# A change to a kernel

A Trainium2 kernel in Tile for eight cores. Each change is traced through the code before it is run; then its result is given, and at the end why.

## The inputs

From the reference program:

~~~python
D_MODEL = 1024
BATCH = 1
SEQ = 512
DEPTH = 1
GRID_W = 64
CTX_LEN = 256
EPS = 1e-6
ROPE_THETA = 10000.0
V_HEAD_DIM = 128
QK_NOPE_DIM = 128
QK_ROPE_DIM = 64
Q_LORA_RANK = 256
KV_LORA_RANK = 256
MLA_HEADS = D_MODEL // (2 * V_HEAD_DIM)
MLA_WIDTH = MLA_HEADS * V_HEAD_DIM
QK_HEAD_DIM = QK_NOPE_DIM + QK_ROPE_DIM
Q_BLOCK = 128
HGRN_KEY_DIM = 128
HGRN_VAL_DIM = 128
HGRN_HEADS = D_MODEL // (2 * HGRN_VAL_DIM)
HGRN_WIDTH = HGRN_HEADS * HGRN_KEY_DIM
CHUNK = 64
MIX_WIDTH = MLA_WIDTH + HGRN_HEADS * HGRN_VAL_DIM
IN_SIZES = (Q_LORA_RANK, KV_LORA_RANK, QK_ROPE_DIM,
            HGRN_WIDTH, HGRN_WIDTH, HGRN_WIDTH, HGRN_WIDTH, HGRN_WIDTH)
IN_COLS = sum(IN_SIZES)
D_FF = -(-8 * D_MODEL // (3 * 256)) * 256
kernel_name = "hymba_mla_hgrn2_dit_block"
_drawn_inputs = setup_float32
def setup_float32(seed: int = 0) -> dict:
    key = jax.random.key(0)
    ks = jax.random.split(key, 24)
    def nrm(k, shape, scale):
        return jax.random.normal(k, shape, jnp.float32) * scale
    def gain(k, shape):
        return 1.0 + nrm(k, shape, 0.05)
    return {
        "x": nrm(ks[0], (BATCH, SEQ, D_MODEL), 1.0),
        "c": nrm(ks[1], (BATCH, D_MODEL), 1.0),
        "ctx": nrm(ks[2], (BATCH, CTX_LEN, D_MODEL), 1.0),
        "c_ctx": nrm(ks[3], (D_MODEL,), 1.0),
        "w_mod": nrm(ks[4], (DEPTH, D_MODEL, 6 * D_MODEL), 0.5 * D_MODEL ** -0.5),
        "b_mod": nrm(ks[5], (DEPTH, 6 * D_MODEL), 0.02),
        "g_norm_mix": gain(ks[6], (DEPTH, D_MODEL)),
        "g_norm_ffn": gain(ks[7], (DEPTH, D_MODEL)),
        "w_in": nrm(ks[8], (DEPTH, D_MODEL, IN_COLS), D_MODEL ** -0.5),
        "g_q_norm": gain(ks[9], (DEPTH, Q_LORA_RANK)),
        "w_uq": nrm(ks[10], (DEPTH, Q_LORA_RANK, MLA_HEADS * QK_HEAD_DIM), Q_LORA_RANK ** -0.5),
        "g_kv_norm": gain(ks[11], (DEPTH, KV_LORA_RANK)),
        "w_ukv": nrm(ks[12], (DEPTH, KV_LORA_RANK, MLA_HEADS * (QK_NOPE_DIM + V_HEAD_DIM)), KV_LORA_RANK ** -0.5),
        "lb_fwd": nrm(ks[13], (DEPTH + 1, HGRN_WIDTH), 0.1),
        "lb_bwd": nrm(ks[14], (DEPTH + 1, HGRN_WIDTH), 0.1),
        "g_hgrn_norm": gain(ks[15], (DEPTH, HGRN_VAL_DIM)),
        "w_out": nrm(ks[16], (DEPTH, MIX_WIDTH, D_MODEL), MIX_WIDTH ** -0.5),
        "w_gate": nrm(ks[17], (DEPTH, D_MODEL, D_FF), D_MODEL ** -0.5),
        "w_up": nrm(ks[18], (DEPTH, D_MODEL, D_FF), D_MODEL ** -0.5),
        "w_down": nrm(ks[19], (DEPTH, D_FF, D_MODEL), D_FF ** -0.5),
        "g_final": gain(ks[20], (D_MODEL,)),
    }
def setup_float32(seed=0):
    import zlib
    import numpy as np
    out = dict(_drawn_inputs(seed))
    spreads = {}
    factors = {'ctx': 5.502,
     'c_ctx': 2.919,
     'g_norm_mix': 3.839,
     'g_norm_ffn': 3.576,
     'g_q_norm': 8.0,
     'w_uq': 3.214,
     'g_kv_norm': 8.0,
     'lb_fwd': 7.306,
     'lb_bwd': 7.534,
     'g_hgrn_norm': 7.772}
    for name, (base, spread) in spreads.items():
        noise = np.random.default_rng([zlib.crc32(name.encode()), seed]).standard_normal(out[name].shape)
        drawn = base * np.exp(spread * noise) if base else spread * noise
        out[name] = __import__('jax').numpy.asarray(drawn.astype(out[name].dtype))
    for name, factor in factors.items():
        out[name] = (out[name] * factor).astype(out[name].dtype)
    return out
def setup_inputs():
    return {k: jnp.asarray(v).astype(jnp.bfloat16) for k, v in setup_float32(0).items()}
~~~

## The kernel

This version passes the check below. Parts that the changes do not touch are left out, as marked.

~~~python
import numpy as np
import concourse.bass as bass
from concourse import mybir
from concourse.masks import make_identity
AF = mybir.ActivationFunctionType
ALU = mybir.AluOpType
AX = mybir.AxisListType
BF = mybir.dt.bfloat16
H16 = mybir.dt.float16
F32 = mybir.dt.float32
G8 = [list(range(8))]
CORES = ("core_a", "core_b", "hbm")
PAIRS = ("core_a", "core_b")
def input_shard_spec():
    return {
        "x": (None, PAIRS, None),
        "ctx": (None, PAIRS, None),
        "c": (None, CORES),
        "c_ctx": (CORES,),
        "w_mod": (None, CORES, None),
        "w_gate": (None, None, CORES),
        "w_up": (None, None, CORES),
        "w_down": (None, CORES, None),
    }
# ... lines 25 to 55 left out
def kernel(tc, ins, outs):
    nc = tc.nc
    E = mybir.EngineType
    with tc.manual_schedule(engines={E.SP, E.PE, E.Activation, E.DVE, E.Pool}):
        _kernel(tc, nc, ins, outs)
def _kernel(tc, nc, ins, outs):
    V, A, P, T, SP = nc.vector, nc.scalar, nc.gpsimd, nc.tensor, nc.sync
    x, ctx = ins["x"][0], ins["ctx"][0]
    w_mod, w_in = ins["w_mod"][0], ins["w_in"][0]
    def after(inst, *deps):
        for dep in deps:
            if dep is not None:
                tc.add_manual_dep(
                    inst.ins, dep.ins.name,
                    mybir.DependencyInfo(mybir.DependencyClass.Sync, mybir.DependencyReason.DATA),
                    reason="load order")
        return inst
    with tc.sbuf_pool(name="sb", bufs=1) as sb, tc.psum_pool(name="ps", bufs=1) as psp:
        TAGS = {"wo": "wh", "fa": "wh", "wga": "wml", "wup": "wm1", "wdn": "msgh", "yr00": "rcvh", "yr01": "rcv",
                "yp00": "wm2", "yp01": "wg", "yp10": "xl", "yr10": "msg", "yr11": "xsq", "fx": "hf"}
        def S(shape, dt, name):
            if name in TAGS.values():
                return sb.tile(shape, dt, name=name, tag=name)
            return sb.tile(shape, dt, name=name, tag=TAGS[name]) if name in TAGS else sb.tile(shape, dt, name=name)
        def P1(name, dt=F32):
            return psp.tile([128, 512 if dt == F32 else 1024], dt, name=name, tag="s", bufs=4)
        def P2(name, tag):
            return psp.tile([128, 1024], F32, name=name, tag=tag)
# ... lines 84 to 94 left out
        V.memset(wsrc[:], 0.0)
        def warm(n):
            junk = P1(f"warm{len(warms)}")
            warms.append(junk)
            for _ in range(n):
                T.matmul(junk[:], wsrc[:, 0:128], wsrc[:], start=True, stop=True)
        warms = []
        WARM1 = 7
        with tc.collective(replica_groups=G8, shared_outs=[t if isinstance(t, bass.AP) else t[:] for t in first], sems=len(first)) as cc:
            sems = iter(cc.sems)
            def gather(out, src, pattern, op="repeat"):
                sem = next(sems)
                inc = cc.remote_dma_broadcast_einops(out, src, remote_sem=sem, **{op: pattern})
                trig = cc.last_trigger
                cc.wait_inc(sem, inc, acquire=[out])
                return trig
# ... lines 111 to 128 left out
            wh = S([128, 4, 8, 256], BF, "wh")
            SP.dma_start(out=wh[:, 0, 0:2], in_=w_in_k[:, 0:2, bass.ds(jj * -1536 + 2112, 256)])
            def load_wh(i):
                return SP.dma_start(out=wh[:, i], in_=w_in_k[:, :, bass.ds(jj * -1536 + (2112 + 256 * i), 256)])
            ident = S([128, 128], BF, "ident")
            make_identity(nc, ident[:])
# ... lines 135 to 162 left out
            V.tensor_tensor(cs[:], cb[:], ce[:], ALU.mult)
            warm(WARM1)
            pm = P1("pm")
            for j in range(16):
                T.matmul(pm[:, 2 * j:2 * j + 2], wm1[:, 128 * j:128 * j + 128], cs[:], start=True, stop=True)
            warm(2)
            psv = P1("psv", BF)
            T.transpose(psv[:, 0:56], sv[0:56, :], ident[0:56, 0:56])
            mown = S([128, 32], F32, "mown")
            mown_done = V.tensor_copy(mown[:], pm[:, 0:32])
            gather(mall[:], mown[:], "R p q -> S p R q")
            tab = S([128, 294], F32, "tab")
            wml = S([128, 8, 576], BF, "wml")
            SP.dma_start(out=wml[:, 0:1, :], in_=w_in_k[:, 0:1, 0:576])
            after(SP.dma_start(out=wh[:, 0, 2:8], in_=w_in_k[:, 2:8, bass.ds(jj * -1536 + 2112, 256)]), mown_done)
            load_wh(1)
            SP.dma_start(out=sv[77:79, :], in_=ins["lb_fwd"][0:2, bass.ds(hd * 128, 128)])
            SP.dma_start(out=sv[79:81, :], in_=ins["lb_bwd"][0:2, bass.ds(hd * 128, 128)])
            load_wh(2)
            SP.dma_start(out=sv[56:64, :], in_=ins["g_norm_ffn"][0].rearrange("(k p) -> k p", p=128))
            SP.dma_start(out=sv[64:72, :], in_=ins["g_final"].rearrange("(k p) -> k p", p=128))
            load_wh(3)
            SP.dma_start(out=sv[72:74, :], in_=ins["g_q_norm"][0].rearrange("(k p) -> k p", p=128))
            SP.dma_start(out=sv[74:76, :], in_=ins["g_kv_norm"][0].rearrange("(k p) -> k p", p=128))
            SP.dma_start(out=wml[:, 1:4, :], in_=w_in_k[:, 1:4, 0:576])
            SP.dma_start(out=sv[76:77, :], in_=ins["g_hgrn_norm"][0:1, :])
            SP.dma_start(out=tab[:], in_=table[bass.ds(pid, 1), :, :].rearrange("o p f -> (o p) f"))
            SP.dma_start(out=wml[:, 4:8, :], in_=w_in_k[:, 4:8, 0:576])
            cosq, sinq = tab[:, 0:64], tab[:, 64:128]
            kcos, mask = tab[:, 128:224], tab[:, 224:288]
            sgn, nsgn, dsel, ndsel, dm1, omd = (tab[:, 288 + i:289 + i] for i in range(6))
            ms1 = S([128, 16, 2], F32, "ms1")
            shm, scm = ms1[:, 0:8, :], ms1[:, 8:16, :]
            am = S([128, 8, 2], F32, "am")
            bT = S([128, 56], F32, "bT")
            def modulation_scalars():
                V.tensor_reduce(ms1[:].rearrange("p j v -> p (j v)"), mall[:].rearrange("p r q -> p q r"), AX.X, ALU.add)
                V.tensor_copy(bT[:], psv[:, 0:56])
                V.tensor_tensor(ms1[:], ms1[:], bT[:, 0:16].unsqueeze(2).to_broadcast([128, 16, 2]), ALU.add)
                V.scalar_tensor_tensor(am[:], scm, 1.0, bT[:, 48:56].unsqueeze(2).to_broadcast([128, 8, 2]),
                                       ALU.add, ALU.mult)
            warm(3)
            xsq = S([128, 1024], BF, "xsq")
            xst = S([128, 2, 3], F32, "xst")
# ... lines 207 to 216 left out
            for v, (n, xs) in enumerate(((128, xl), (64, xc))):
# ... lines 218 to 221 left out
                if v == 1:
                    modulation_scalars()
                    V.tensor_tensor(hf[:, 0:4, 0:128], pxv[0], am[:, 0:4, 0:1].to_broadcast([128, 4, 128]), ALU.mult)
                    warm(2)
                V.tensor_scalar(dg[0:n, v, 0:n], ident[0:n, 0:n], xst[0:n, v, 2:3], None, ALU.mult)
                for k in range(8):
# ... lines 228 to 236 left out
            hm = S([128, 8, 96], H16, "hm")
            A.activation(hm[:, :, 0:64], h[:, :, bass.ds(pp * 64, 64)], AF.Copy)
            A.activation(hm[:, :, 64:96], h[:, :, bass.ds(pp * 32 + 128, 32)], AF.Copy)
            wkp = S([128, 8, 64], BF, "wkp")
            def rope_columns(kk):
                src = wml[:, kk, 512:576]
                for b in range(2):
                    P.tensor_copy(wkp[:, kk].rearrange("p k (a b c) -> p k a b c", a=2, b=2)[:, :, :, b],
                                  src.rearrange("p k (a b c) -> p k a b c", a=2, b=2)[:, :, :, 1 - b])
            gT = S([128, 25], F32, "gT")
            g2T, gfT, ghT = gT[:, 0:8], gT[:, 8:16], gT[:, 20:21]
            lb = S([128, 3], F32, "lb")
            def small_vectors():
                psv2 = P1("psv2", BF)
                T.transpose(psv2[:, 0:81], sv[0:81, :], ident[0:81, 0:81])
                V.tensor_copy(gT[:], psv2[:, 56:81])
                lbt = S([128, 6], F32, "lbt")
                V.tensor_tensor(lbt[:, 0:2], gT[:, 22:25:2], gT[:, 21:24:2], ALU.subtract)
                V.tensor_tensor(lbt[:, 2:3], lbt[:, 1:2], lbt[:, 0:1], ALU.subtract)
                V.scalar_tensor_tensor(lbt[:, 3:4], lbt[:, 2:3], dsel, lbt[:, 0:1], ALU.mult, ALU.add)
                V.tensor_scalar(lbt[:, 3:4], lbt[:, 3:4], 80.0, None, ALU.min)
                A.activation(lbt[:, 4:5], lbt[:, 3:4], AF.Exp)
                V.tensor_scalar(lbt[:, 4:5], lbt[:, 4:5], 1.0, None, ALU.add)
                V.reciprocal(lb[:, 0:1], lbt[:, 4:5])
                V.tensor_scalar(lb[:, 1:2], lb[:, 0:1], -1.0, 1.0, ALU.mult, ALU.add)
                V.tensor_scalar(lb[:, 2:3], lb[:, 0:1], 1.0, -1.0, ALU.mult, ALU.add)
            msgh = S([128, 2, 8, 192], H16, "msgh")
            def evacuate(eng, kind, head, n, src):
                dst = msgh[:, kind].rearrange("p (x h) c -> p x h c", x=2)[:, :, head:head + n, :]
                src = src.unsqueeze(1).to_broadcast([128, 2, n, 192])
                if eng == "A":
                    return A.activation(dst, src, AF.Copy)
                return V.tensor_copy(dst, src)
            def project(ph, c, t0, t1, ks, count, todo):
                for k in ks:
                    for b in range(2):
                        T.matmul(ph[:, 192 * b + t0:192 * b + t1], wh[:, c, k, 128 * b:128 * b + 128],
                                 h[:, k, t0:t1], start=(count == 0), stop=(count == todo - 1))
                        count += 1
# ... lines 276 to 283 left out
                if c == 1:
                    gather(rcvh[:, 0], msgh[:, 0], "R p S c -> S p R c", op="rearrange")
                    rope_columns(slice(0, 4))
            for b in range(2):
                ph = P1(f"ph3{b}")
                for k in range(8):
                    T.matmul(ph[:, 0:192], wh[:, 3, k, 128 * b:128 * b + 128], h[:, k, :],
                             start=(k == 0), stop=(k == 7))
                hg_last = evacuate("VA"[b], 1, 2 + b, 1, ph[:, 0:192].unsqueeze(1))
            hg_send = gather(rcvh[:, 1], msgh[:, 1], "R p S c -> S p R c", op="rearrange")
            rope_columns(slice(4, 8))
            small_vectors()
            wuq = S([128, 2, 768], BF, "wuq")
            after(SP.dma_start(out=wuq[:], in_=ins["w_uq"][0].rearrange("(k p) c -> p k c", p=128)), hg_last)
            wukv = S([128, 2, 1024], BF, "wukv")
            wukv_src = ins["w_ukv"][0].rearrange("(k p) c -> p k c", p=128)
            SP.dma_start(out=wukv[:, :, 0:512], in_=wukv_src[:, :, 0:512])
            SP.dma_start(out=wukv[:, :, 512:1024], in_=wukv_src[:, :, 512:1024])
            wg = S([128, 8, 512], BF, "wg")
            wm2 = S([128, 4096], BF, "wm2")
            for i in range(2):
                SP.dma_start(out=wg[:, 4 * i:4 * i + 4], in_=w_in_k[:, 4 * i:4 * i + 4, 1600:2112])
            xo = S([64, 1024], BF, "xo")
            SP.dma_start(out=xo[:], in_=x[bass.ds(jj * 64, 64), :])
            SP.dma_start(out=wm2[:, 0:2048], in_=w_mod[:, 2048:4096])
            pl = P1("pl")
# ... lines 310 to 329 left out
            fx = S([128, 768], F32, "fx")
            sg = S([128, 768], F32, "sg")
            lgp = S([128, 776], F32, "lgp")
            P.memset(lgp[:, 0:1], 0.0)
            kk_ = S([128, 768], BF, "kk_")
            pieces = (slice(0, 384), slice(384, 768))
            def raw_gates():
                for t0, c0, n, tt in ((0, 0, 128, slice(0, 3)), (384, 0, 128, slice(3, 4)), (512, 128, 64, slice(0, 4))):
                    nt = tt.stop - tt.start
                    V.tensor_scalar(fx[:, t0:t0 + nt * n].rearrange("p (t c) -> p t c", t=nt),
                                    rg[:, bass.ds(dv, 1), tt, c0:c0 + n].rearrange("p o t c -> p (o t) c"), -44.0, None, ALU.max)
            lnf = S([128, 768], F32, "lnf")
            def gates(pc):
                if pc.start:
                    A.activation(fx[:, pc], fx[:, pc], AF.Exp, scale=-1.0)
                A.activation(lgp[:, 1 + pc.start:1 + pc.stop], fx[:, pc], AF.Ln, scale=lb[:, 0:1], bias=1.0)
                A.activation(lnf[:, pc], fx[:, pc], AF.Ln, bias=1.0)
            def keys(pc):
                A.activation(sg[:, pc], lnf[:, pc], AF.Exp, scale=-1.0)
            c31 = fb[:, 11:20]
            c31m = S([128, 9], F32, "c31m")
# ... lines 351 to 360 left out
                def logs():
                    eng.tensor_tensor(lgp[:, o + 1:o + 385], lgp[:, o + 1:o + 385], lnf[:, pc], ALU.subtract)
                def sums():
                    V.tensor_reduce(c31[:, cl], chunks[:, 0:nl, 0:32], AX.X, ALU.add)
                    V.tensor_copy(lg63[:, cl], chunks[:, 0:nl, 63])
                    V.tensor_scalar(c31m[:, cr], c31[:, cr], ndsel, None, ALU.mult)
                def firsts():
                    V.scalar_tensor_tensor(chunks[:, :, 0], c31[:, cr], dm1, chunks[:, :, 0], ALU.mult, ALU.add)
                    V.scalar_tensor_tensor(before[:, :, 0], before[:, :, 0], omd, c31m[:, cr], ALU.mult, ALU.add)
                def scan():
                    V.tensor_tensor_scan(erf[:, pc], rm[:, pc], lgp[:, bass.ds(dv * -1 + (o + 1), 384)], 0.0,
                                         ALU.mult, ALU.add)
# ... lines 373 to 375 left out
            pvt = psp.tile([128, 2048], H16, name="pvt", tag="d1")
# ... lines 377 to 413 left out
            def keys_mla(heads):
                for hh in heads:
                    for kt in range(2):
                        T.matmul(pk[:, 96 * hh:96 * hh + 96], wukv[:, kt, 256 * hh:256 * hh + 128],
                                 l[:, 128 + 96 * kt:224 + 96 * kt], start=(kt == 0), stop=(kt == 1))
# ... lines 419 to 423 left out
            for hh in range(4):
                for kt in range(2):
                    T.matmul(pq[:, 64 * hh:64 * hh + 64], wuq[:, kt, 192 * hh:192 * hh + 128],
                             l[:, 64 * kt:64 * kt + 64], start=(kt == 0), stop=(kt == 1))
            for sw in range(2):
                for hh in range(4):
                    c0 = 256 * sw + 64 * hh
                    for kt in range(2):
                        T.matmul(pqr[0:64, c0:c0 + 64], wqp[:, kt, hh] if sw else wuq[:, kt, 192 * hh + 128:192 * hh + 192],
                                 l[:, 64 * kt:64 * kt + 64], start=(kt == 0), stop=(kt == 1))
            pkv = pk[:, 0:384].rearrange("p (h t) -> p h t", h=4)
# ... lines 435 to 452 left out
            V.tensor_tensor(qt2[:], pqr[0:64, 256:512].rearrange("p (a t) -> p a t", a=4),
                            sinq[0:64].unsqueeze(1).to_broadcast([64, 4, 64]), ALU.mult)
            qv1 = qt1[:].rearrange("p h (f x i) -> p h f x i", f=2, x=2)
            qv2 = qt2[:].rearrange("p h (f x i) -> p h f x i", f=2, x=2)
            for xx in range(2):
                q_last = (V, P)[xx].tensor_tensor(msg[0:64, 4 * xx:4 * xx + 4, 128:160].rearrange("p h (f i) -> p h f i", f=2),
                                         qv1[:, :, :, xx, :], qv2[:, :, :, xx, :], ALU.add)
            qk_send = gather(rcv[:], msg[:], "R p S c -> S p R c", op="rearrange")
            keys(pieces[1])
            identf = S([128, 128], F32, "identf")
            def pool_late():
                P.tensor_scalar(kk_[:, 0:384], sg[:, 0:384], lb[:, 2:3], lb[:, 1:2], ALU.mult, ALU.add)
                P.tensor_copy(vmsg[0:96, 4:8, :], vmsg[0:96, 0:4, :])
                P.tensor_copy(identf[:], ident[:])
                v_send = gather(vr[:], vmsg[:], "R p S c -> S p R c", op="rearrange")
                return v_send
            wo = S([128, 8, 1024], BF, "wo")
            wo_src = ins["w_out"][0].rearrange("(k p) c -> p k c", p=128)
            after(SP.dma_start(out=wm2[:, 2048:4096], in_=w_mod[:, 4096:6144]), q_last)
            for i in (2, 3, 0):
                SP.dma_start(out=wo[:, 2 * i:2 * i + 2, :], in_=wo_src[:, 2 * i:2 * i + 2, :])
            vh = S([128, 8, 128], H16, "vh")
            pg = P1("pg")
            for hh in range(4):
                for k in range(8):
# ... lines 478 to 481 left out
            def scores(qt):
                psS = P2(f"psS{qt}", "d0")
                qn = qsb[:, 0, qt].rearrange("p r i -> p (r i)")
                qp = qsb[:, 1, qt].rearrange("p r i -> p (r i)")
                for b in range(2):
                    T.matmul(psS[:, 512 * b:512 * b + 384], qn, rcv[:, 4 * b:4 * b + 4, 32:128], start=True, stop=False)
                for b in range(2):
                    T.matmul(psS[:, 512 * b:512 * b + 384], qp[0:64, :], rcv[0:64, 4 * b:4 * b + 4, 160:256],
                             start=False, stop=True)
                return psS
            v_send = pool_late()
            sums1()
            firsts1()
            scan1()
            A.activation(vh[0:64, 4:8].rearrange("p j c -> p (j c)"), pvt[0:64, 512:1024], AF.Copy)
            gx = S([128, 256], F32, "gx")
            gc = S([128, 256], F32, "gc")
            A.activation(gc[:], pg[:, 0:256], AF.Relu, bias=c44[:])
            V.tensor_tensor(bct[:], erf[:, 767:768], omd, ALU.mult)
            A.activation(ek[:, 512:768], erf[:, 512:768], AF.Exp, scale=nsgn, bias=bct[:])
            A.activation(ek[:, 384:512], erf[:, 384:512], AF.Exp, scale=nsgn)
            A.activation(eq[:], erf[:, 0:512], AF.Exp, scale=sgn)
            V.tensor_copy(fb[:, 21:29], e63)
            V.tensor_tensor(fb[:, 1:9], e63, lg63[:], ALU.add)
            F = S([128, 8], F32, "F")
            V.tensor_tensor(F[:], fb[:, bass.ds(dv * -10 + 11, 8)], fb[:, bass.ds(dv * -8 + 20, 8)], ALU.add)
            V.tensor_scalar(kk_[:, 384:768], sg[:, 384:768], lb[:, 2:3], lb[:, 1:2], ALU.mult, ALU.add)
            V.tensor_copy(vh[:, 0:4].rearrange("p j c -> p (j c)"), pvt[:, 0:512])
            warm(4)
            V.tensor_tensor(kd[:, 512:768], kk_[:, 512:768], ek[:, 512:768], ALU.mult)
            V.tensor_tensor(kd[:, 0:512], kk_[:, 0:512], ek[:, 0:512], ALU.mult)
            V.tensor_tensor(qd[:].rearrange("p (t c) -> p t c", t=4), rq[:, :, 0:128],
                            eq[:].rearrange("p (t c) -> p t c", t=4), ALU.mult)
            V.tensor_copy(qsb[:, 0], rcv[:, :, 0:32].rearrange("p r (f i) -> p f r i", f=2))
            V.tensor_copy(qsb[:, 1], rcv[:, :, 128:160].rearrange("p r (f i) -> p f r i", f=2))
            V.tensor_tensor(kc[:], kd[:, 0:512], kk_[:, 0:512], ALU.min)
            pktc, pkt = P1("pktc", BF), P1("pkt", BF)
            for c in range(4):
                T.transpose(pktc[0:64, 128 * c:128 * c + 128], kd[:, 512 + 64 * c:576 + 64 * c], ident[:])
# ... lines 521 to 528 left out
            def ds_off(c):
                return (c % 2) * 512 + (c // 2) * 128
            pdc, pdl = P1("pdc"), P2("pdl", "d1")
            for c in range(4):
# ... lines 533 to 549 left out
            def softmax_max(qt, psS):
                sv_ = psS[:].rearrange("p (b c) -> p b c", b=2)[:, :, 0:384]
                mx = S([128, 4], F32, f"mx{qt}")
                V.tensor_reduce(mx[:, 0:1], sv_, AX.XY, ALU.max)
                V.tensor_scalar(mx[:, 1:2], mx[:, 0:1], -scale, None, ALU.mult)
                return mx, S([128, 768], H16, f"pe{qt}")
            def softmax_exp(sm, psS):
                mx, pe = sm
                sv_ = psS[:].rearrange("p (b c) -> p b c", b=2)[:, :, 0:384]
                A.activation(pe[:].rearrange("p (b c) -> p b c", b=2), sv_, AF.Exp, scale=scale, bias=mx[:, 1:2],
                             accum_out=mx[:, 2:3])
            def weights(qt, mx):
                V.reciprocal(mx[:, 3:4], mx[:, 2:3])
                dq = S([128, 128], H16, f"dq{qt}")
                V.tensor_scalar(dq[:], ident[:], mx[:, 3:4], None, ALU.mult)
                return dq
            def probs(qt, pe, dq):
                ppt = [P1(f"ppt{qt}{b}") for b in range(2)]
                for r in range(8):
                    T.matmul(ppt[r // 4][0:96, 128 * (r % 4):128 * (r % 4) + 128], pe[:, 96 * r:96 * r + 96],
                             dq[:], start=True, stop=True)
                return S([96, 8, 128], H16, f"pT{qt}"), ppt
            def out_mla(qt, pT):
                po = P1(f"po{qt}")
                for r in range(8):
                    T.matmul(po[:, 0:128], vr[0:96, r, :], pT[:, r, :], start=(r == 0), stop=(r == 7))
                return po
            def send_mla(qt, po):
                oms = S([128, 8, 16], BF, f"oms{qt}")
                evacuated = A.activation(oms[:].rearrange("p r t -> p (r t)"), po[:, 0:128], AF.Copy)
                return evacuated, gather(omr[qt][:], oms[:], "R p S c -> S p R c", op="rearrange")
            def evac(eng, pT, ppt, b):
                dst, src = pT[:, 4 * b:4 * b + 4, :].rearrange("p r c -> p (r c)"), ppt[b][0:96, :]
                if eng is A:
                    A.activation(dst, src, AF.Copy)
                else:
                    V.tensor_copy(dst, src)
            st = [S([128, 128], F32, f"st{i}") for i in range(8)]
            us, us25 = S([128, 8 * 128], BF, "us"), S([128, 2 * 128], BF, "us25")
            def chain(i):
                V.scalar_tensor_tensor(st[i + 1][:], st[i][:], F[:, bass.ds(dv * (7 - 2 * i) + i, 1)],
                                       pdl[:, bass.ds(dv * (ds_off(7 - i) - ds_off(i)) + ds_off(i), 128)],
                                       ALU.mult, ALU.add)
            def chunk_state(i):
                if i in (2, 5):
                    s = i // 3
                    P.tensor_scalar(us25[:, bass.ds(dp * (128 * (1 - 2 * s)) + 128 * s, 128)], st[i][:],
                                    F[:, bass.ds(dp * (7 - 2 * i) + i, 1)], None, ALU.mult)
                else:
                    A.activation(us[:, bass.ds(da * (128 * (7 - 2 * i)) + 128 * i, 128)], st[i][:], AF.Copy,
                                 scale=F[:, bass.ds(da * (7 - 2 * i) + i, 1)])
            pxr = P1("pxr", BF)
            for k in range(8):
# ... lines 603 to 614 left out
            def max_piece(b, q):
                V.tensor_reduce(mx0[:, 4 + 2 * b + q:5 + 2 * b + q], psS0[:, 512 * b + 192 * q:512 * b + 192 * q + 192],
                                AX.X, ALU.max)
# ... lines 618 to 642 left out
            for c in range(8):
                u = us25[:, 128 * (c // 3):128 * (c // 3) + 128] if c in (2, 5) else us[:, 128 * c:128 * c + 128]
                T.matmul(poh[c % 2][:, 64 * (c // 2):64 * (c // 2) + 64], u,
                         qd[:, 64 * c:64 * c + 64], start=False, stop=(c // 2 == 3))
            warm(1)
            pT0, ppt0 = probs(0, sm0[1], dq0)
            psS1 = scores(1)
            ohs = S([128, 4, 2, 64], BF, "ohs")
            A.activation(ohs[:, :, 0, :], poh[0][:, 0:256].rearrange("p (c t) -> p c t", t=64), AF.Copy)
            ohs_v = V.tensor_copy(ohs[:, :, 1, :], poh[1][:, 0:256].rearrange("p (c t) -> p c t", t=64))
            oh_send = gather(ohr[:], ohs[:].rearrange("p c e t -> p (c e) t"), "R p S c -> S p R c", op="rearrange")
            evac(A, pT0, ppt0, 0)
            evac(V, pT0, ppt0, 1)
            po0 = out_mla(0, pT0)
            warm(1)
            osum = S([128, 4, 64], F32, "osum")
            ohv = ohr[:].rearrange("p (d h) t -> p d h t", d=2)
            V.tensor_tensor(osum[:], ohv[:, 0], ohv[:, 1], ALU.add)
            osf = osum[:].rearrange("p h t -> p (h t)")
            osq = S([128, 256], BF, "osq")
            A.activation(osq[:], osf, AF.Square)
            oms0, om_send0 = send_mla(0, po0)
            sm1 = softmax_max(1, psS1)
            pso = P1("pso")
            T.matmul(pso[:, 0:256], ones[:], osq[:], start=True, stop=True)
            warm(4)
            orr = S([128, 256], F32, "orr")
            A.activation(orr[:], pso[:, 0:256], AF.Ln, scale=1.0 / 128, bias=eps[:])
            A.activation(orr[:], orr[:], AF.Exp, scale=-0.5)
            softmax_exp(sm1, psS1)
            og = S([128, 256], F32, "og")
            V.scalar_tensor_tensor(og[:], osf, ghT, gs[:], ALU.mult, ALU.mult)
            yh = S([128, 4, 64], BF, "yh")
            V.tensor_tensor(yh[:].rearrange("p h t -> p (h t)"), og[:], orr[:], ALU.mult)
            def bcf(v, n=32):
                return v.unsqueeze(2).to_broadcast([128, v.shape[1], n])
            ms2 = S([128, 32], F32, "ms2")
            gt1, sh2, sc2, gt2 = (ms2[:, 8 * i:8 * i + 8] for i in range(4))
# ... lines 681 to 691 left out
            wga = S([128, 8, 352], BF, "wga")
            wga_src = ins["w_gate"][0].rearrange("(k p) c -> p k c", p=128)
            for i in (1,):
                after(SP.dma_start(out=wo[:, 2 * i:2 * i + 2, :], in_=wo_src[:, 2 * i:2 * i + 2, :]), ohs_v)
            SP.dma_start(out=wga[:, 0:4], in_=wga_src[:, 0:4])
            after(SP.dma_start(out=wga[:, 4:8], in_=wga_src[:, 4:8]), oms0)
            wup = S([128, 8, 352], BF, "wup")
            wup_src = ins["w_up"][0].rearrange("(k p) c -> p k c", p=128)
            SP.dma_start(out=wup[:, 0:4], in_=wup_src[:, 0:4])
            SP.dma_start(out=wup[:, 4:8], in_=wup_src[:, 4:8])
            x1, x1_done = [], []
            def mix_hgrn(f):
                pmx = P1(f"pmx{f}")
                for m in range(8):
                    for k in range(4):
                        T.matmul(pmx[:, 32 * m:32 * m + 32], wo[:, 4 + k, 128 * m:128 * m + 128],
                                 yh[:, k, 32 * f:32 * f + 32], start=(m == 0 and k == 0), stop=False)
                return pmx
            def mix_mla(f, pmx):
                ym = omr[f][:].rearrange("p (x h) t -> p h x t", x=2)
                for m in range(8):
                    for k in range(4):
                        T.matmul(pmx[:, 32 * m:32 * m + 32], wo[:, k, 128 * m:128 * m + 128], ym[:, k],
                                 start=False, stop=(m == 7 and k == 3))
                return pmx[:, 0:256].rearrange("p (m t) -> p m t", m=8)
            def mix_send(f, pmx):
                ts = slice(32 * f, 32 * f + 32)
                xa = S([128, 8, 32], F32, f"xa{f}")
                xab = S([128, 8, 32], BF, f"xab{f}")
                V.tensor_tensor(xa[:], pmx, bcf(ga[:]), ALU.mult)
                V.tensor_tensor(xab[:], xa[:], xTa[:, :, ts], ALU.add)
                send = gather(h2a[f][:], xab[:], "R p k t -> S p R k t")
                x1f = S([128, 8, 32], F32, f"x1{f}")
                x1.append(x1f)
                V.tensor_tensor(x1f[:], pmx, bcf(gt1), ALU.mult)
                x1_done.append(V.tensor_tensor(x1f[:], x1f[:], xT[:, :, ts], ALU.add))
                x1q = S([128, 8, 32], BF, f"x1q{f}")
                A.activation(x1q[:], x1f[:], AF.Square)
                return x1q, send
            def norm_half(f, x1q):
                ps1 = P1(f"ps1{f}")
                for m in range(8):
                    T.matmul(ps1[:, 0:32], ones[:], x1q[:, m, :], start=(m == 0), stop=(m == 7))
                r1 = S([128, 32], F32, f"r1{f}")
                A.activation(r1[:], ps1[:, 0:32], AF.Ln, scale=1.0 / 1024, bias=eps[:])
                A.activation(r1[:], r1[:], AF.Exp, scale=-0.5)
                gather(r1a[f][:], r1[:], "R p t -> S p R t")
            acts = [S([128, 3, 256], BF, f"act{f}") for f in range(2)]
            def gate_up(f, i):
                n = 128 if i < 2 else 96
                pgu = P1(f"pgu{f}{i}")
                pga, pup = pgu[0:n, 0:256], pgu[0:n, 256:512]
                for pdst, w in ((pga, wga), (pup, wup)):
                    for k in range(8):
                        T.matmul(pdst, w[:, k, 128 * i:128 * i + n], h2a[f][:, :, k, :], start=(k == 0), stop=(k == 7))
                return pgu
            def scaled(f, i, pgu):
                n = 128 if i < 2 else 96
                pga, pup = pgu[0:n, 0:256], pgu[0:n, 256:512]
                sx = sb.tile([128, 256], F32, name=f"sx{f}{i}", tag="sx", bufs=2)
                gr = sb.tile([128, 256], F32, name=f"gr{f}{i}", tag="gr", bufs=2)
                ur = sb.tile([128, 256], F32, name=f"ur{f}{i}", tag="ur", bufs=2)
                r = r1a[f][0:n].rearrange("p r t -> p (r t)")
                V.tensor_tensor(gr[0:n, :], pga, r, ALU.mult)
                A.activation(sx[0:n, :], gr[0:n, :], AF.Silu, bias=wb[0:n, 2 * i:2 * i + 1])
                V.tensor_tensor(ur[0:n, :], pup, r, ALU.mult)
                def product():
                    V.scalar_tensor_tensor(acts[f][0:n, i, :], ur[0:n, :], wb[0:n, 2 * i + 1:2 * i + 2], sx[0:n, :],
                                           ALU.add, ALU.mult)
                return product
            pmx0 = mix_hgrn(0)
            pT1, ppt1 = probs(1, sm1[1], dq1)
            evac(A, pT1, ppt1, 0)
            evac(V, pT1, ppt1, 1)
            pmx0 = mix_mla(0, pmx0)
            po1 = out_mla(1, pT1)
            oms1, om_send1 = send_mla(1, po1)
            pmx1 = mix_hgrn(1)
            warm(1)
            x1q0, h2_send = mix_send(0, pmx0)
            pb = P1("pb")
            for q, w in enumerate((wga, wup)):
                for i in range(3):
                    n = 128 if i < 2 else 96
                    for k in range(8):
                        c0 = 32 * (2 * i + q)
                        T.matmul(pb[0:n, c0:c0 + 32], w[:, k, 128 * i:128 * i + n], sh2w[:, k, :],
                                 start=(k == 0), stop=(k == 7))
            wb = S([128, 6], F32, "wb")
            pbv = pb[:, 0:192].rearrange("p (j c) -> p j c", c=32)
            V.tensor_copy(wb[:, 0:4], pbv[:, 0:4, 0])
            V.tensor_copy(wb[0:96, 4:6], pbv[0:96, 4:6, 0])
            norm_half(0, x1q0)
            pmx1 = mix_mla(1, pmx1)
            x1q1, h2_send = mix_send(1, pmx1)
            wdn = S([128, 3, 1024], BF, "wdn")
            after(SP.dma_start(out=wdn[:, 0:2, :], in_=ins["w_down"][0, 0:256, :].rearrange("(k p) c -> p k c", p=128)),
                  x1_done[-1])
            SP.dma_start(out=wdn[0:96, 2, :], in_=ins["w_down"][0, 256:352, :])
            pg0 = gate_up(0, 0)
            norm_half(1, x1q1)
            A.preload_act_table_set("silu_and_others")
            product = scaled(0, 0, pg0)
        blocks = [[slice(q, 7 + q, 2) for q in range(2)], [slice(q, q + 3, 2) for q in (0, 1, 4, 5)]]
        yrs = [[S([128, 8, 4, 32], BF, f"yr0{i}") for i in range(2)], [S([128, 8, 2, 32], BF, f"yr1{i}") for i in range(4)]]
        fo = S([64, 1024], BF, "fo")
        fa = S([64, 4, 8, 256], BF, "fa")
        second = [*yrs[0], *yrs[1], fa]
        with tc.collective(replica_groups=G8, shared_outs=[t[:] for t in second], sems=len(second) + 7) as cc2:
            sems2 = iter(cc2.sems)
            def gather(out, src, pattern, op="repeat"):
                sem = next(sems2)
                inc = cc2.remote_dma_broadcast_einops(out, src, remote_sem=sem, **{op: pattern})
                trig = cc2.last_trigger
                cc2.wait_inc(sem, inc, acquire=[out])
                return trig
            ysend = []
            yps = [[S([128, 8, 4, 32], BF, f"yp0{i}") for i in range(2)], [S([128, 8, 2, 32], BF, f"yp1{i}") for i in range(4)]]
            def exchange(f, i):
                ysend.append(gather(yrs[f][i][:], yps[f][i][:], "R p S m t -> S p R m t", op="rearrange"))
            def down(f):
                pd = [P2(f"pd{f}0", "d0")[:, 0:512], P2(f"pd{f}1", "d1")[:, 0:512], P1(f"pd{f}2")[:], P1(f"pd{f}3")[:]]
                def mm(m, i):
                    n = 128 if i < 2 else 96
                    T.matmul(pd[m // 2][:, 256 * (m % 2):256 * (m % 2) + 256], wdn[0:n, i, 128 * m:128 * m + 128],
                             acts[f][0:n, i, :], start=(i == 0), stop=(i == 2))
                def evacuate(m):
                    for q in range(2):
                        mq = m + q
                        dst = yps[0][q][:, :, m // 2, :] if f == 0 else yps[1][m // 4 * 2 + q][:, :, m % 4 // 2, :]
                        src = pd[m // 2][:, 256 * q:256 * q + 256].rearrange("p (r t) -> p r t", r=8)
                        if q == 1:
                            A.activation(dst, src, AF.Copy, scale=gt2[:, mq:mq + 1])
                        else:
                            V.tensor_scalar(dst, src, gt2[:, mq:mq + 1], None, ALU.mult)
                for i in range(2):
                    for m in range(8):
                        T.matmul(pd[m // 2][:, 256 * (m % 2):256 * (m % 2) + 256], wdn[:, i, 128 * m:128 * m + 128],
                                 acts[f][:, i, :], start=(i == 0 and m % 2 == 0), stop=False)
                for m in range(8):
                    T.matmul(pd[m // 2][:, 256 * (m % 2):256 * (m % 2) + 256], wdn[0:96, 2, 128 * m:128 * m + 128],
                             acts[f][0:96, 2, :], start=False, stop=(m % 2 == 1))
                    if m % 2 == 1:
                        evacuate(m - 1)
                    if m % 4 == 3 and f == 1:
                        for q in (0, 1):
                            exchange(1, m // 4 * 2 + q)
                if f == 0:
                    for q in (0, 1):
                        exchange(0, q)
            x2qs = [S([128, 8, 32], BF, f"x2q{f}") for f in range(2)]
            xgs = [S([128, 8, 32], BF, f"xg{f}") for f in range(2)]
            def reduce0():
                x20 = [S([128, 4, 32], F32, f"x20{q}") for q in range(2)]
                x1e, x1o = (x1[0][:, ms] for ms in blocks[0])
                ysum = S([128, 4, 32], F32, "ysum")
                V.tensor_reduce(ysum[:], yrs[0][0][:].rearrange("p r m t -> p m t r"), AX.X, ALU.add)
                half = S([128, 4, 4, 32], F32, "half")
                P.tensor_tensor(half[:], yrs[0][1][:, 0:4], yrs[0][1][:, 4:8], ALU.add)
                P.tensor_tensor(half[:, 0:2], half[:, 0:2], half[:, 2:4], ALU.add)
                P.tensor_tensor(half[:, 0], half[:, 0], half[:, 1], ALU.add)
                P.tensor_tensor(x20[1][:], half[:, 0], x1o, ALU.add)
                P.tensor_tensor(xgs[0][:, blocks[0][1]], x20[1][:], bcf(gfT[:, blocks[0][1]]), ALU.mult)
                def rest():
                    V.tensor_tensor(x20[0][:], ysum[:], x1e, ALU.add)
                    A.activation(x2qs[0][:, blocks[0][0]], x20[0][:], AF.Square)
                    V.tensor_tensor(xgs[0][:, blocks[0][0]], x20[0][:], bcf(gfT[:, blocks[0][0]]), ALU.mult)
                    A.activation(x2qs[0][:, blocks[0][1]], x20[1][:], AF.Square)
                return rest
            def residual1():
                py = [P2(f"py{i}", f"d{i}") for i in range(2)]
                for i in range(4):
                    ms, dst = blocks[1][i], py[i // 2][:, 64 * (i % 2):64 * (i % 2) + 64]
                    T.matmul(dst.rearrange("p (m t) -> p m t", m=2), identf[:], x1[1][:, ms],
                             start=(i % 2 == 0), stop=False)
                return py
            def reduce1(py):
                for i in range(4):
                    dst = py[i // 2][:, 64 * (i % 2):64 * (i % 2) + 64]
                    for r in range(8):
                        T.matmul(dst, ident[:], yrs[1][i][:, r].rearrange("p m t -> p (m t)"),
                                 start=False, stop=(i % 2 == 1 and r == 7))
                    if i % 2 == 1:
                        ms = slice(2 * i - 2, 2 * i + 2)
                        x2 = py[i // 2][:, 0:128].rearrange("p (q m t) -> p m q t", q=2, m=2)
                        A.activation(x2qs[1][:, ms].rearrange("p (m q) t -> p m q t", q=2), x2, AF.Square)
                        V.tensor_tensor(xgs[1][:, ms].rearrange("p (m q) t -> p m q t", q=2), x2,
                                        gfT[:, ms].rearrange("p (m q) -> p m q", q=2).unsqueeze(3).to_broadcast([128, 2, 2, 32]),
                                        ALU.mult)
            def final(f):
                rows = slice(32 * f, 32 * f + 32)
                ps2 = P1(f"ps2{f}")
                pfo = [P1(f"pfo{f}{q}", BF) for q in range(2)]
                def transposes(q):
                    for m in range(4 * q, 4 * q + 4):
                        T.transpose(pfo[q][rows, 128 * (m % 4):128 * (m % 4) + 128], xgs[f][:, m, :], ident[:],
                                    tile_position=(0, 32 * f))
                transposes(0)
                for m in range(8):
                    T.matmul(ps2[rows, 0:1], x2qs[f][:, m, :], ones[:, 0:1], start=(m == 0), stop=(m == 7),
                             tile_position=(0, 32 * f))
                transposes(1)
                r2 = S([64, 1], F32, f"r2{f}")
                A.activation(r2[rows], ps2[rows, 0:1], AF.Ln, scale=1.0 / 1024, bias=eps[rows, :])
                r2_done = A.activation(r2[rows], r2[rows], AF.Exp, scale=-0.5)
                if f == 1:
                    for store in stores:
                        store(r2_done)
                for q in (0, 2, 1, 3):
                    cols = slice(256 * q, 256 * q + 256)
                    src = pfo[q // 2][rows, 256 * (q % 2):256 * (q % 2) + 256]
                    if q < 2:
                        A.activation(fo[rows, cols], src, AF.Copy, scale=r2[rows])
                    else:
                        V.tensor_scalar(fo[rows, cols], src, r2[rows], None, ALU.mult)
                dst = outs[0][0].rearrange("(r f p) c -> f p r c", f=2, p=32)[f]
                for q in (0, 2, 1, 3):
                    cols = slice(256 * q, 256 * q + 256)
                    gather(fa[rows, q], fo[rows, cols], "R p c -> S p R c")
                for q in (0, 2, 1, 3):
                    cols = slice(256 * q, 256 * q + 256)
                    if f == 0 and q % 2 == 1:
                        stores.append(lambda dep, cols=cols, q=q: after(
                            SP.dma_start(out=dst[:, :, cols], in_=fa[rows, q]), dep))
                    else:
                        after(SP.dma_start(out=dst[:, :, cols], in_=fa[rows, q]), ysend[-1])
            stores = []
            for f, i in ((0, 1), (0, 2), (1, 0)):
                last, product = product, scaled(f, i, gate_up(f, i))
                last()
            down(0)
            product()
            product = scaled(1, 1, gate_up(1, 1))
            product()
            pgu = gate_up(1, 2)
            rest = reduce0()
            product = scaled(1, 2, pgu)
            product()
            rest()
            down(1)
            A.preload_act_table_set("natural_log_exp_and_others")
            sums = residual1()
            final(0)
            reduce1(sums)
            final(1)
~~~

## The check

Each version is built for the chip and then run in the instruction-level simulator with its race detector on. The run must end, and the outputs must be finite and agree with the reference within bounds. A version can fail by a data race, a semaphore race, a deadlock, NaN or inf, wrong values, a read of memory that it has not written, or a refusal by the build. The simulator fills memory that was never written with NaN and refuses most reads of bytes that still belong to an earlier tile. Tile gives a tile its slot at its first write; tiles of one tag take their slots in the order in which the code first writes them, while other ready work may be reordered; a deadlock over slots is found when the kernel is built.

## Change 1, to the kernel above

~~~diff
--- before.py
+++ after.py
@@ -186,7 +186,7 @@
             SP.dma_start(out=sv[74:76, :], in_=ins["g_kv_norm"][0].rearrange("(k p) -> k p", p=128))
             SP.dma_start(out=wml[:, 1:4, :], in_=w_in_k[:, 1:4, 0:576])
             SP.dma_start(out=sv[76:77, :], in_=ins["g_hgrn_norm"][0:1, :])
-            SP.dma_start(out=tab[:], in_=table[bass.ds(pid, 1), :, :].rearrange("o p f -> (o p) f"))
+            SP.dma_start(out=tab[:, 288:294], in_=table[bass.ds(pid, 1), :, 288:294].rearrange("o p f -> (o p) f"))
             SP.dma_start(out=wml[:, 4:8, :], in_=w_in_k[:, 4:8, 0:576])
             cosq, sinq = tab[:, 0:64], tab[:, 64:128]
             kcos, mask = tab[:, 128:224], tab[:, 224:288]
@@ -293,8 +293,9 @@
             hg_send = gather(rcvh[:, 1], msgh[:, 1], "R p S c -> S p R c", op="rearrange")
             rope_columns(slice(4, 8))
             small_vectors()
+            after(SP.dma_start(out=tab[:, 0:288], in_=table[bass.ds(pid, 1), :, 0:288].rearrange("o p f -> (o p) f")), hg_last)
             wuq = S([128, 2, 768], BF, "wuq")
-            after(SP.dma_start(out=wuq[:], in_=ins["w_uq"][0].rearrange("(k p) c -> p k c", p=128)), hg_last)
+            SP.dma_start(out=wuq[:], in_=ins["w_uq"][0].rearrange("(k p) c -> p k c", p=128))
             wukv = S([128, 2, 1024], BF, "wukv")
             wukv_src = ins["w_ukv"][0].rearrange("(k p) c -> p k c", p=128)
             SP.dma_start(out=wukv[:, :, 0:512], in_=wukv_src[:, :, 0:512])
@@ -462,6 +463,7 @@
             identf = S([128, 128], F32, "identf")
             def pool_late():
                 P.tensor_scalar(kk_[:, 0:384], sg[:, 0:384], lb[:, 2:3], lb[:, 1:2], ALU.mult, ALU.add)
+                P.tensor_scalar(kk_[:, 384:768], sg[:, 384:768], lb[:, 2:3], lb[:, 1:2], ALU.mult, ALU.add)
                 P.tensor_copy(vmsg[0:96, 4:8, :], vmsg[0:96, 0:4, :])
                 P.tensor_copy(identf[:], ident[:])
                 v_send = gather(vr[:], vmsg[:], "R p S c -> S p R c", op="rearrange")
@@ -505,7 +507,6 @@
             V.tensor_tensor(fb[:, 1:9], e63, lg63[:], ALU.add)
             F = S([128, 8], F32, "F")
             V.tensor_tensor(F[:], fb[:, bass.ds(dv * -10 + 11, 8)], fb[:, bass.ds(dv * -8 + 20, 8)], ALU.add)
-            V.tensor_scalar(kk_[:, 384:768], sg[:, 384:768], lb[:, 2:3], lb[:, 1:2], ALU.mult, ALU.add)
             V.tensor_copy(vh[:, 0:4].rearrange("p j c -> p (j c)"), pvt[:, 0:512])
             warm(4)
             V.tensor_tensor(kd[:, 512:768], kk_[:, 512:768], ek[:, 512:768], ALU.mult)
@@ -654,7 +655,6 @@
             evac(A, pT0, ppt0, 0)
             evac(V, pT0, ppt0, 1)
             po0 = out_mla(0, pT0)
-            warm(1)
             osum = S([128, 4, 64], F32, "osum")
             ohv = ohr[:].rearrange("p (d h) t -> p d h t", d=2)
             V.tensor_tensor(osum[:], ohv[:, 0], ohv[:, 1], ALU.add)
@@ -665,7 +665,7 @@
             sm1 = softmax_max(1, psS1)
             pso = P1("pso")
             T.matmul(pso[:, 0:256], ones[:], osq[:], start=True, stop=True)
-            warm(4)
+            warm(5)
             orr = S([128, 256], F32, "orr")
             A.activation(orr[:], pso[:, 0:256], AF.Ln, scale=1.0 / 128, bias=eps[:])
             A.activation(orr[:], orr[:], AF.Exp, scale=-0.5)
@@ -721,6 +721,8 @@
                 V.tensor_tensor(xa[:], pmx, bcf(ga[:]), ALU.mult)
                 V.tensor_tensor(xab[:], xa[:], xTa[:, :, ts], ALU.add)
                 send = gather(h2a[f][:], xab[:], "R p k t -> S p R k t")
+                return lambda: mix_rest(f, pmx, ts, send)
+            def mix_rest(f, pmx, ts, send):
                 x1f = S([128, 8, 32], F32, f"x1{f}")
                 x1.append(x1f)
                 V.tensor_tensor(x1f[:], pmx, bcf(gt1), ALU.mult)
@@ -760,15 +762,16 @@
                                            ALU.add, ALU.mult)
                 return product
             pmx0 = mix_hgrn(0)
+            pmx0 = mix_mla(0, pmx0)
             pT1, ppt1 = probs(1, sm1[1], dq1)
             evac(A, pT1, ppt1, 0)
+            rest0 = mix_send(0, pmx0)
             evac(V, pT1, ppt1, 1)
-            pmx0 = mix_mla(0, pmx0)
             po1 = out_mla(1, pT1)
             oms1, om_send1 = send_mla(1, po1)
             pmx1 = mix_hgrn(1)
             warm(1)
-            x1q0, h2_send = mix_send(0, pmx0)
+            x1q0, h2_send = rest0()
             pb = P1("pb")
             for q, w in enumerate((wga, wup)):
                 for i in range(3):
@@ -783,7 +786,7 @@
             V.tensor_copy(wb[0:96, 4:6], pbv[0:96, 4:6, 0])
             norm_half(0, x1q0)
             pmx1 = mix_mla(1, pmx1)
-            x1q1, h2_send = mix_send(1, pmx1)
+            x1q1, h2_send = mix_send(1, pmx1)()
             wdn = S([128, 3, 1024], BF, "wdn")
             after(SP.dma_start(out=wdn[:, 0:2, :], in_=ins["w_down"][0, 0:256, :].rearrange("(k p) c -> p k c", p=128)),
                   x1_done[-1])
@@ -926,11 +929,11 @@
             pgu = gate_up(1, 2)
             rest = reduce0()
             product = scaled(1, 2, pgu)
+            A.preload_act_table_set("natural_log_exp_and_others")
             product()
             rest()
             down(1)
-            A.preload_act_table_set("natural_log_exp_and_others")
+            final(0)
             sums = residual1()
-            final(0)
             reduce1(sums)
             final(1)
~~~

### Trace

1. The hunks, in order.
- The `tab` load narrows to `tab[:, 288:294]`.
- A second load of `tab[:, 0:288]` is added after `small_vectors()`, tied to `hg_last`. The `wuq` load loses its own tie.
- `pool_late` gains a write of `kk_[:, 384:768]` on GpSimd, and the VectorE instruction for the same columns goes.
- `warm(1)` after `po0` goes, and `warm(4)` after `pso` becomes `warm(5)` (PSUM tag "s", 4 slots).
- `mix_send` is cut in two, with the second half in `mix_rest`. `mix_mla(0)` moves before `probs(1)`, and the first half of `mix_send(0)` moves between the two evacuations of `pT1`.
- The table preload moves above `product()`, and `final(0)` moves above `residual1()` (tags "s", "d0", "d1").

2. The split load: are all 294 columns written? 0:288 and 288:294 meet without gap or overlap. `cosq` 0:64, `sinq` 64:128, `kcos` 128:224 and `mask` 224:288 lie in the late piece. The six scalars at 288+i, i=0..5, end at 294, so they lie in the early piece. `small_vectors()` reads `dsel`, column 290, and that is early. Both sides use matching widths, 6 and 288, and the same `bass.ds(pid, 1)` on SP.

3. Does any reader of columns 0:288 precede the late load in the code? The printed lines between the two loads use `ms1`, `am`, `hm`, `wkp`, `gT`, `lbt` and `msgh`; of `tab` they use only `dsel`. `sinq[0:64]` is first seen in the rotation of queries, well after the load. Lines 207-216, 218-221, 228-236 and 276-283 are left out; a read of `mask` or `kcos` there would find unwritten bytes. Their surroundings are input norm, transposes and projection, which have no use for rope tables or a chunk mask.

4. Can the tie to `hg_last` close a loop? `hg_last` is the evacuation with head 3 on ScalarE, fed by `wh[:, 3]`, whose load stands earlier on SP. Nothing before it needs `wuq`, `wukv` or the late table columns in the printed code. `wuq` without its tie is a load into its own tile. The tie named "load order" was not guarding reused bytes, because `wuq` has no entry in `TAGS`. SP issues it after the tied load in any case, and its readers are tracked through the tile.

5. `kk_[:, 384:768]` on GpSimd: are `sg[:, 384:768]` and `lb` written by then? `keys(pieces[1])` is called before `pool_late` is even defined, and it writes `sg[:, 384:768]` on ScalarE. `lb[:, 1:3]` comes from `small_vectors()`. Between the call of `pool_late` and the removed line stand `sums1`, `firsts1`, `scan1`, the `vh`, `gc`, `bct`, `ek`, `eq`, `fb` and `F` lines; by the printed lines none of these writes `sg`, `lb` or `kk_`. All operands are SBUF, so the Trainium skill's rule that GpSimd cannot touch PSUM is met. The form equals that of the 0:384 line beside it.

6. Readers of that half: `kd[:, 512:768]` reads `kk_[:, 512:768]`, and `kd[:, 0:512]` and `kc` read up to 512, all later on VectorE. Tile sees a write on one engine and a read on the other and adds a semaphore. The GpSimd instruction waits for the ScalarE `Exp`, which needs nothing that follows it on GpSimd, so `v_send` is only delayed.

7. Warm-up: does moving one matmul upset tag "s"? The first-write order becomes `ppt00`, `ppt01`, `po0`, `pso`, one junk tile, `pmx0`, `ppt10`, `ppt11`, `po1`, `pmx1`. `ppt00` and `ppt01` are freed by `evac` on ScalarE and VectorE before `po0` can even be computed. The junk tile and `pmx0` can thus take their slots. `ppt10` and `ppt11` can take `po0`'s slot, freed by the `oms0` copy, and `pso`'s, freed by the `Ln`. Neither of those waits for PE work after `pso`. `warm(5)` writes one junk tile five times with start set, and nobody reads it.

8. `pmx0` lives until `mix_rest`. Live at `pmx1`: `pmx0`, possibly `po1`, and `ppt10`, `ppt11`, which both evacuations have released because `out_mla(1)` needs the whole of `pT1`. So a slot is free. Suppose slots instead rotated strictly and `pmx1` needed `pmx0`'s: the last reads of `pmx0` are `xa` and `x1f` on VectorE, which depend on `pmx0`, `ga`, `gt1` and `xT`, never on `pmx1`. No circle arises either way.

9. Does `mix_mla(0)` before `probs(1)` make PE wait on something PE still has to produce? It reads `omr[0]`, filled by `oms0` from `po0` on every core; `po0` is earlier on PE. It reads `wo[:, 0:4]`; the piece 2:4 is loaded after `ohs_v`, also earlier. On every core the needed send stands ahead of the wait, so no cross-core loop.

10. VectorE order: `evac(A)`, then `xa`, `xab`, the `h2a[0]` send, then `evac(V)`. The `xa` read waits for the last matmul into `pmx0`, issued before `probs(1)`. PE's `po1` waits for `evac(V)`, which waits only on `xa` and `xab`. The accumulation runs start on m=0, k=0 and stop on m=7, k=3, in one bank, with no other group in it. Per the Trainium skill, a start clears bits for its whole bank, and `ppt10` sits in another bank.

11. Semaphores: `gather` takes `next(sems)`. The order was `omr[1]`, `h2a[0]`; now it is `h2a[0]`, `omr[1]`. All eight cores run the same code, so the pairing agrees, and the count of gathers is unchanged against `sems=len(first)`. Even with triggers and waits in one queue, the `h2a[0]` send depends on `omr[0]` and not on `omr[1]`, so `omr[1]` behind it cannot block it.

12. Python names: `rest0` closes over `f`, `pmx`, `ts` and `send` as arguments. `mix_rest` is defined before `rest0()` is called and returns `x1q, send`, the two values unpacked. `mix_send(1, pmx1)()` runs after `rest0()`, so `x1` and `x1_done` keep the order 0, 1, and `x1_done[-1]` is still half 1.

13. Preload: between its new place and `final(0)` ScalarE runs `Square` and `Copy`, then `Ln` and `Exp`. The `Silu` of `scaled(1, 2, pgu)` is issued before it. The Trainium skill calls copy-like cheap functions filler in every set, and says the back end puts a load before any activation needing one, so wrong tables do not follow.

14. `final(0)` before `residual1()`: it needs `xgs[0]` and `x2qs[0]`, written by `reduce0` and `rest()`. It uses tag "s" while `py0`, `py1` use "d0", "d1", so each tag keeps its own order: `pd10` then `py0`; `pd12`, `pd13`, `pfo00`, `ps20`, `pfo01`. Its gathers still follow the four exchanges of `down(1)`, and `stores` exists before. `reduce1(sums)` finds `py` begun by `residual1` with start already issued.

15. Weighing: no step reached a fault. The riskiest new access is any read of `tab[:, 0:288]`, since the bytes now arrive later; the late load's place ahead of the printed `sinq` read closes it, apart from left-out lines. The next is `pmx0`, which lives until `mix_rest`, closed by the release of `ppt10` and `ppt11`. The forecast is a pass.

Verdict before the run: it passes the check (chance of passing: 86 in 100).

### Result

The version passed the check.

## Why change 1 passed

A near version read memory that it had not written, or went out of bounds:

~~~text
concourse.bass_interp.WorkerFailure: Worker process crashed during simulation: 1 (exit code 1), 2 (exit code 1), 3 (exit code 1), 4 (exit code 1), 5 (exit code 1), 6 (exit code 1), 7 (exit code 1), 8 (exit code 1)
Worker 1 raised RuntimeError: Attempt to read data for sbuf tensor tab_207 (id: 38) accessed memory that's uninitialized
(The other workers' errors are in this exception's `raised`, and on stderr.)
~~~

From that version to this one:

~~~diff
--- before.py
+++ after.py
@@ -187,4 +187,5 @@
             SP.dma_start(out=wml[:, 1:4, :], in_=w_in_k[:, 1:4, 0:576])
             SP.dma_start(out=sv[76:77, :], in_=ins["g_hgrn_norm"][0:1, :])
+            SP.dma_start(out=tab[:, 288:294], in_=table[bass.ds(pid, 1), :, 288:294].rearrange("o p f -> (o p) f"))
             SP.dma_start(out=wml[:, 4:8, :], in_=w_in_k[:, 4:8, 0:576])
             cosq, sinq = tab[:, 0:64], tab[:, 64:128]
@@ -293,5 +294,5 @@
             rope_columns(slice(4, 8))
             small_vectors()
-            after(SP.dma_start(out=tab[:], in_=table[bass.ds(pid, 1), :, :].rearrange("o p f -> (o p) f")), hg_last)
+            after(SP.dma_start(out=tab[:, 0:288], in_=table[bass.ds(pid, 1), :, 0:288].rearrange("o p f -> (o p) f")), hg_last)
             wuq = S([128, 2, 768], BF, "wuq")
             SP.dma_start(out=wuq[:], in_=ins["w_uq"][0].rearrange("(k p) c -> p k c", p=128))
~~~

The weak place is `tab`. Its bytes now arrive in two loads, and one reader comes before the second. `small_vectors()` uses `dsel`, which the line `sgn, nsgn, dsel, ndsel, dm1, omd = (tab[:, 288 + i:289 + i] for i in range(6))` places at column 290.

In the near version the only load of `tab` stood after the call `small_vectors()`. Tile can make a read wait only for a write that the code has already issued, so the read of `dsel` had no write to wait for. The simulator fills unwritten memory with NaN and refused the read: "sbuf tensor tab_207 ... accessed memory that's uninitialized". The message names the tile but not the instruction; the passing version moves only columns 288 to 293 ahead, so the refused read lay in them, and `dsel` in `small_vectors()` is their printed reader ahead of that load.

Here `SP.dma_start(out=tab[:, 288:294], ...)` stands at the old place of the load, ahead of `small_vectors()`, so columns 288 to 293 have a writer that the read waits for. Columns 0 to 287 follow after `small_vectors()`, ahead of the printed read of `sinq`. The two ranges meet at 288 and cover all 294 columns. The rule comes from the message and from what Tile can wait for: bytes that an instruction such as this read of `dsel` takes must be written, in program order, before it.

On a chip. No chip run of this version is shown, and a pass in the simulator leaves that open.

The trace in hindsight. The forecast was right. Steps 2 and 3 decided it: the column map, and `dsel` at column 290 as the printed read of `tab` between the two loads.

Step 10 is wrong in a detail: it puts `evac(A, ...)` and the send in VectorE's order, but `evac(A, ...)` is an `A.activation` on ScalarE and the send is no VectorE instruction. VectorE runs `xa`, `xab` and then `evac(V, ...)`, which also waits for the matmuls into `ppt11`, not for `xa` and `xab` only; those matmuls stand ahead of `po1` on PE, so the conclusion holds. Step 3 rested on left-out lines when it ruled out earlier reads of `kcos` or `mask`; the run settles that doubt, since such a read would have met unwritten bytes. Step 11 left open "Even with triggers and waits in one queue"; `cc.wait_inc` by default executes nothing and holds no engine, and later accesses to the acquired buffer wait.

To carry over. When a load is split and part of it moved later, map every named view to its columns and check that each reader, calls of helper functions included, comes after the load that writes those columns.
